# A change to a kernel

A Trainium2 kernel in Tile. Each change is traced through the code before it is run; then its result is given, and at the end why.

## The inputs

From the reference program:

~~~python
D_MODEL = 2048
BATCH = 1
SEQ = 512
DEPTH = 2
DEC_BATCH = 1
DEC_SEQ = 64
PAST_LEN = 128
CHUNK = 64
N_MIXERS = 2
N_A_LAYERS = (DEPTH + 1) // 2
N_B_LAYERS = DEPTH // 2
EPS = 1e-6
NEG_INF = -1e30
A_HEADS = 16
A_HEAD_DIM = D_MODEL // A_HEADS
A_WIDTH = A_HEADS * A_HEAD_DIM
A_LEFT_CHUNKS = 8
A_WINDOW = A_LEFT_CHUNKS * CHUNK
A_BAND = A_WINDOW + CHUNK
REL_CLIP = 128
A_SCALE = A_HEAD_DIM ** -0.5
B_HEADS = 16
B_NOPE = 128
B_ROPE = 64
B_V = 128
B_QK = B_NOPE + B_ROPE
B_Q_RANK = D_MODEL // 4
B_KV_RANK = 512
B_WIDTH = B_HEADS * B_V
B_IN = B_Q_RANK + B_KV_RANK + B_ROPE + B_WIDTH
B_SCALE = B_QK ** -0.5
ROPE_THETA = 10000.0
Q_BLOCK = 128
kernel_name = 'hybrid_chunkband_mla_streaming_step'
_drawn_inputs = setup_inputs
def setup_inputs(seed: int = 0) -> dict:
    key = jax.random.key(seed)
    ks = jax.random.split(key, 26)
    f32 = jnp.float32
    def nrm(k, shape, scale):
        return jax.random.normal(k, shape, f32) * scale
    def gain(k, shape):
        return 1.0 + 0.01 * jax.random.normal(k, shape, f32)
    a_cache = min(A_WINDOW, PAST_LEN)
    na, nb = N_A_LAYERS, N_B_LAYERS
    return {
        'x_prompt': nrm(ks[0], (BATCH, SEQ, D_MODEL), 1.0),
        'x_sample': nrm(ks[1], (DEC_BATCH, DEC_SEQ, D_MODEL), 1.0),
        'cache_a_k': nrm(ks[2], (na, DEC_BATCH, a_cache, A_HEADS, A_HEAD_DIM), 1.0),
        'cache_a_v': nrm(ks[3], (na, DEC_BATCH, a_cache, A_HEADS, A_HEAD_DIM), 1.0),
        'cache_b_ckv': nrm(ks[4], (nb, DEC_BATCH, PAST_LEN, B_KV_RANK), 1.0),
        'cache_b_krope': nrm(ks[5], (nb, DEC_BATCH, PAST_LEN, B_ROPE), 1.0),
        'a_ln': gain(ks[6], (na, D_MODEL)),
        'w_a_in': nrm(ks[7], (na, D_MODEL, 4 * A_WIDTH), D_MODEL ** -0.5),
        'a_q_norm': gain(ks[8], (na, A_HEAD_DIM)),
        'a_k_norm': gain(ks[9], (na, A_HEAD_DIM)),
        'a_rel_bias': nrm(ks[10], (na, A_HEADS, 2 * REL_CLIP + 1), 0.2),
        'w_a_out': nrm(ks[11], (na, A_WIDTH, D_MODEL), A_WIDTH ** -0.5),
        'b_ln': gain(ks[12], (nb, D_MODEL)),
        'w_b_in': nrm(ks[13], (nb, D_MODEL, B_IN), D_MODEL ** -0.5),
        'b_q_a_norm': gain(ks[14], (nb, B_Q_RANK)),
        'w_b_uq': nrm(ks[15], (nb, B_Q_RANK, B_HEADS * B_QK), B_Q_RANK ** -0.5),
        'b_kv_a_norm': gain(ks[16], (nb, B_KV_RANK)),
        'w_b_uk': nrm(ks[17], (nb, B_KV_RANK, B_HEADS * B_NOPE), B_KV_RANK ** -0.5),
        'w_b_uv': nrm(ks[18], (nb, B_KV_RANK, B_HEADS * B_V), B_KV_RANK ** -0.5),
        'b_q_nope_norm': gain(ks[19], (nb, B_NOPE)),
        'b_k_nope_norm': gain(ks[20], (nb, B_NOPE)),
        'b_q_rope_norm': gain(ks[21], (nb, B_ROPE)),
        'b_k_rope_norm': gain(ks[22], (nb, B_ROPE)),
        'w_b_out': nrm(ks[23], (nb, B_WIDTH, D_MODEL), B_WIDTH ** -0.5),
    }
def setup_inputs(seed=0):
    import zlib
    import numpy as np
    out = dict(_drawn_inputs(seed))
    spreads = {}
    factors = {'a_ln': 5.536,
     'a_q_norm': 8.0,
     'a_k_norm': 5.043,
     'a_rel_bias': 4.244,
     'b_ln': 5.72,
     'b_q_a_norm': 8.0,
     'b_kv_a_norm': 5.603,
     'b_q_nope_norm': 8.0,
     'b_k_nope_norm': 8.0,
     'b_q_rope_norm': 8.0,
     'b_k_rope_norm': 6.953,
     'cache_a_k': 8.0,
     'cache_a_v': 8.0}
    for name, (base, spread) in spreads.items():
        noise = np.random.default_rng([zlib.crc32(name.encode()), seed]).standard_normal(out[name].shape)
        drawn = base * np.exp(spread * noise) if base else spread * noise
        out[name] = __import__('jax').numpy.asarray(drawn.astype(out[name].dtype))
    for name, factor in factors.items():
        out[name] = (out[name] * factor).astype(out[name].dtype)
    return out
~~~

## The kernel

This version passes the check below. Parts that the changes do not touch are left out, as marked.

~~~python
import numpy as np
import concourse.bass as bass
import concourse.tile as tile
from concourse import mybir
F32 = mybir.dt.float32
F32R = mybir.dt.float32r
AF = mybir.ActivationFunctionType
ALU = mybir.AluOpType
P = 128
D = 2048
KT = 16
NS = 64
NP = 512
N = NS + NP
NC = 128
NK = NC + N
PK = NC + NS
H = 16
EPS = 1e-6
BIG = 1e30
HUGE = 3e38
A_SCALE = 128 ** -0.5
B_SCALE = 192 ** -0.5
WH = 512
G_LNA, G_LNB, G_CQ, G_CKV, G_AQ, G_AK, G_QN, G_KN, G_QR, G_KR = 0, 16, 32, 36, 40, 41, 42, 43, 44, 45
N_G = 46
class Order:
    def __init__(self, slots):
        self.now = 0.0
        self.free = {t: [0.0] * n for t, n in slots.items()}
        self.streams = []
        self.count = 0
    def spawn(self, rank, gen):
        self.streams.append([rank, self.count, gen, 0.0])
        self.count += 1
        self.streams.sort(key=lambda s: s[:2])
    def ready_at(self, w):
        if w is None:
            return 0.0
        if isinstance(w, str):
            return min(self.free[w])
        if callable(w):
            return 0.0 if w() else None
        return w
# ... lines 45 to 57 left out
    def take(self, tag):
        f = self.free[tag]
        f[f.index(min(f))] = float("inf")
    def give(self, tag, after):
        f = self.free[tag]
        f[f.index(float("inf"))] = self.now + after
class Weights:
    def __init__(self, load, parts, ahead):
        self.load, self.parts, self.ahead = load, list(parts), ahead
        self.next, self.got = 0, []
    def prefetch(self, n):
        while len(self.got) < n and self.next < len(self.parts):
            self.got.append(self.load(*self.parts[self.next]))
            self.next += 1
    def get(self, ahead=None):
        self.prefetch((self.ahead if ahead is None else ahead) + 1)
        return self.got.pop(0)
def build(tc, xT, wa_in, wa_out, wb_in, wuq, wuk, wuqr, wuv, wb_out, kcT, vc, ckvcT, krcT, gains, rtab,
          ident, cosT, sinT, yT, kT, vT, ckvT, krT):
    nc = tc.nc
    nc.scalar.preload_act_table_set("natural_log_exp_and_others")
    with tc.manual_schedule(engines={mybir.EngineType.PE}):
        encoder(tc, xT, wa_in, wa_out, wb_in, wuq, wuk, wuqr, wuv, wb_out, kcT, vc, ckvcT, krcT, gains, rtab,
                ident, cosT, sinT, yT, kT, vT, ckvT, krT)
def encoder(tc, xT, wa_in, wa_out, wb_in, wuq, wuk, wuqr, wuv, wb_out, kcT, vc, ckvcT, krcT, gains, rtab,
            ident, cosT, sinT, yT, kT, vT, ckvT, krT):
    nc = tc.nc
    ACT = nc.scalar
    V = nc.vector
    od_ = Order({"mm": 2, "st": 1, "x": 2})
    def pool(name, bufs=1, side="left", space=None):
        kw = dict(name=name, bufs=bufs)
        if space is None:
            kw["side"] = side
            kw["reuse_waits"] = "tile"
        else:
            kw["space"] = space
        g = tc.tile_pool(**kw)
        return g, g.__enter__()
    def close(g):
        g.__exit__(None, None, None)
    g_d, dram = pool("dram", space=bass.MemoryType.DRAM)
    g_p, psum = pool("psum", space=bass.MemoryType.PSUM)
    g_c, cp = pool("const")
    g_w, wp = pool("weights")
    x1d = dram.tile([D, N], F32, name="x1d")
    od = dram.tile([D, N], F32, name="od")
    qrd = dram.tile([D, N], F32, name="qrd")
    qd = dram.tile([D, N], F32, name="qd")
    def ps_of(tag, name):
        od_.take(tag)
        if tag == "x":
            return psum.tile([P, 512], F32, tag="x", bufs=2, name=name)
        return psum.tile([P, 2, 512], F32, tag=tag, bufs=2 if tag == "mm" else 1, name=name)
    def two(ap):
        return ap.rearrange("p (c n) -> p c n", c=2)
    def matmul(out, lhs, rhs, start, stop, **kw):
        n = rhs.shape[-1]
        if rhs.dtype == F32R:
            od_.now += (n / 2.4 + 3) / 1e3 if n >= 256 else 0.213
        else:
            od_.now += 4 * (n / 2.4 + 2) / 1e3
        nc.tensor.matmul(out, lhs, rhs, start=start, stop=stop, **kw)
    def transpose(out, in_):
        od_.now += 0.109 * in_.shape[-1] / P
        nc.tensor.transpose(out=out, in_=in_, identity=idt)
    idt = cp.tile([P, P], F32, name="idt")
    gn = cp.tile([P, N_G], F32, name="gn")
    nc.gpsimd.dma_start(gn, gains)
    nc.gpsimd.dma_start(idt, ident)
    ones = cp.tile([P, P], F32R, name="ones")
    V.memset(ones.bitcast(F32), 1.0)
    blk = cp.tile([P, P], F32R, name="blk")
    V.memset(blk.bitcast(F32), 0.0)
    V.memset(blk[0:64, 0:64].bitcast(F32), 1.0)
    V.memset(blk[64:128, 64:128].bitcast(F32), 1.0)
    gs = cp.tile([P, 8], F32, name="gs")
    epst = cp.tile([P, 1], F32, name="epst")
    V.memset(epst, EPS)
    onet = cp.tile([P, 1], F32, name="onet")
    V.memset(onet, 1.0)
    def gain(col, to, factor):
        V.tensor_scalar_mul(gs[:, to:to + 1], gn[:, col:col + 1], factor)
        return gs[:, to:to + 1]
    gaq = gain(G_AQ, 0, A_SCALE / 256)
    gak = gain(G_AK, 1, -1.0 / 256)
    gqn = gain(G_QN, 2, B_SCALE / 256)
    gkn = gain(G_KN, 3, -1.0 / 256)
    gqr = gain(G_QR, 4, B_SCALE / 128)
    gkr = gain(G_KR, 5, -1.0 / 128)
    gkva = cp.tile([P, 4], F32, name="gkva")
    V.tensor_scalar_mul(gkva, gn[:, G_CKV:G_CKV + 4], -1.0 / 1024)
    gcq = cp.tile([P, 4], F32, name="gcq")
    V.tensor_scalar_mul(gcq, gn[:, G_CQ:G_CQ + 4], -1.0 / 1024)
    def split(src, hi, lo):
        ACT.copy(hi, src)
        V.tensor_tensor(out=lo, in0=src, in1=hi.bitcast(F32), op=ALU.subtract)
    def split_g(src, col, hi, lo):
        ACT.activation(hi, src, AF.Identity, scale=col)
        V.scalar_tensor_tensor(out=lo, in0=src, scalar=col, in1=hi.bitcast(F32),
                               op0=ALU.mult, op1=ALU.subtract)
    def wload(src, name):
        raw = wp.tile([P, WH], F32, tag="wraw", bufs=WRAW, name=name + "r")
        hi = wp.tile([P, WH], F32R, tag="whi", bufs=WHL, name=name + "h")
        lo = wp.tile([P, WH], F32R, tag="wlo", bufs=WHL, name=name + "l")
        nc.sync.dma_start(raw if len(src.shape) == 2 else raw.rearrange("p (w n) -> p w n", w=src.shape[1]), src)
        split(raw, hi, lo)
        return hi, lo
    def parts_of(w2d, tiles, name, n=4):
        for m in tiles:
            for part in range(n):
                yield w2d[m * P:(m + 1) * P, part * WH:(part + 1) * WH], f"{name}{m}_{part}"
    def mm3(out, lhs, rhs, first, last):
        for j, (a, b) in enumerate(((0, 0), (0, 1), (1, 0))):
            for c in range(len(out)):
                matmul(out[c], lhs[a], rhs[c][b], start=first and j == 0, stop=last and j == 2)
    def proj(ps, ws, xs, width, nkt=KT):
        hh = width // 2
        for kt in range(nkt):
            if kt % 4 == 0:
                hi, lo = ws.get()
            s = slice(kt % 4 * P, kt % 4 * P + P)
            mm3([ps[:, c, :hh] for c in range(2)], (hi[:, s], lo[:, s]),
                [[x[:, c * hh:(c + 1) * hh] for x in xs[kt]] for c in range(2)], kt == 0, kt == nkt - 1)
            yield None
    def two_first(parts):
        parts = list(parts)
        return [parts[j // 2 + j % 2 * 4] for j in range(8)] + parts[8:]
    def both(pss, name, ws, xs, before):
        for m in range(2):
            yield "mm"
            pss.append(ps_of("mm", f"{name}{m}"))
        gens = [proj(ps, ws, xs, N) for ps in pss]
        for kt in range(KT):
            yield from before(kt)
            for g in gens[:1] if kt >= KT - 2 else gens:
                next(g)
                yield None
        yield from gens[1]
    def beside(gen, other, n):
        for j, w in enumerate(gen):
            yield w
            if j % n == 0:
                next(other, None)
    def block_operands(o, o2, pool, name):
        L, R = slice(0, 288), slice(288, 576)
        X = {1: [], 2: [], 3: [], 4: [], 5: [], 6: [], 7: []}
        for j in range(8):
            X[1].append([x[:, L] for x in o2[j]])
            X[2].append([x[:, L] for x in o2[j + 8]])
            X[3].append([x[:, R] for x in o2[j + 8]])
        def put(p, j, src):
            if p == 4:
                hi, lo = [x[:, R] for x in o2[j]]
            else:
                hi = pool.tile([P, 288], F32R, tag="T", bufs=48, name=f"{name}T{p}h{j}")
                lo = pool.tile([P, 288], F32R, tag="T", bufs=48, name=f"{name}T{p}l{j}")
            split(src, hi, lo)
            X[p].append((hi, lo))
        def less(out, a, b):
            V.tensor_tensor(out=out, in0=a, in1=b, op=ALU.subtract)
        def neither(out, a, b):
            V.scalar_tensor_tensor(out=out, in0=a, scalar=-1.0, in1=b, op0=ALU.mult, op1=ALU.subtract)
        def form():
            for j in range(8):
                a, b = o(j)
                less(a[:, L], a[:, L], a[:, R])
                put(5, j, a[:, L])
                less(a[:, R], b[:, R], a[:, R])
                put(7, j, a[:, R])
                neither(b[:, R], b[:, R], a[:, L])
                put(6, j, b[:, R])
                neither(b[:, L], b[:, L], b[:, R])
                late.append(b[:, L])
                yield None
        def last():
            for j in range(8):
                put(4, j, late[j])
        late = []
        return X, form(), last
    SEQ = 5, 1, 2, 6, 4, 7, 3
    def block_weights(w2d, pairs, raw_tile, sum_tile, name):
        def loads():
            for m1, m2 in pairs:
                S = {}
                def block(i, k, c):
                    m, part = (m1, m2)[i - 1], 2 * k - 2 + c
                    return w2d[m * P:(m + 1) * P, part * WH:(part + 1) * WH]
                def add(t, src):
                    nc.gpsimd.dma_start(t, src, accum_op=ALU.add)
                for p in SEQ:
                    for c in range(2):
                        n_ = f"{name}{m1}p{p}{c}"
                        if p == 5:
                            t = S[c] = sum_tile(n_)
                        elif p in (6, 3):
                            t = S[c]
                        else:
                            t = raw_tile(n_)
                        if p in (1, 7):
                            nc.sync.dma_start(t, block(1, 1, c))
                        elif p == 2:
                            nc.sync.dma_start(t, block(1, 2, c))
                        elif p == 4:
                            nc.sync.dma_start(t, block(2, 2, c))
                        elif p == 5:
                            nc.sync.dma_start(t, block(2, 1, c))
                        if p == 5:
                            add(t, block(2, 2, c))
                        elif p == 6:
                            add(t, block(1, 1, c))
                        elif p == 3:
                            add(t, block(1, 2, c))
                        elif p == 7:
                            add(t, block(2, 1, c))
                        yield t, n_
        raws = Ahead(loads(), LOADS)
        for _ in range(14 * len(pairs)):
            src, n_ = raws.get()
            hi = wp.tile([P, WH], F32R, tag="whi", bufs=WHL, name=n_ + "h")
            lo = wp.tile([P, WH], F32R, tag="wlo", bufs=WHL, name=n_ + "l")
            split(src, hi, lo)
            yield hi, lo
    class Ahead:
        def __init__(self, gen, n):
            self.gen, self.n, self.got = gen, n, []
        def fill(self, n):
            while len(self.got) < n:
                x = next(self.gen, None)
                if x is None:
                    break
                self.got.append(x)
        def get(self):
            self.fill(self.n + 1)
            return self.got.pop(0)
    def block_pairs(w2d, X, pairs, raw_tile, sum_tile, residual, out_tile, done, name):
        L, R = slice(0, 288), slice(288, 576)
        ws = Ahead(block_weights(w2d, pairs, raw_tile, sum_tile, name), WHL - 2)
        for m1, m2 in pairs:
            n_ = f"{name}{m1}"
            x1, x2 = residual(m1), residual(m2)
            y1, y2 = out_tile(m1), out_tile(m2)
            for p in SEQ:
                if p == 1:
                    yield "mm"
                    a = ps_of("mm", n_ + "a")[:, 0, :288]
                elif p in (5, 2, 4):
                    yield "x"
                    b = ps_of("x", f"{n_}p{p}")[:, :288]
                if p == 5:
                    c5 = b
                ps = a if p in (1, 6, 7) else c5 if p in (5, 3) else b
                for c in range(2):
                    hi, lo = ws.get()
                    for j in range(4):
                        s = slice(j * P, (j + 1) * P)
                        xh, xl = X[p][4 * c + j]
                        ends = c == 1 and j == 3
                        begins = p not in (6, 7, 3) and c == 0 and j == 0
                        matmul(ps, hi[:, s], xh, begins, False, skip_group_check=True)
                        matmul(ps, hi[:, s], xl, False, False, skip_group_check=True)
                        matmul(ps, lo[:, s], xh, False, ends, skip_group_check=True)
                        yield None
                with tc.high_priority():
                    if p == 7:
                        V.tensor_tensor(out=two(y2), in0=two(y2), in1=ps[:, None, :].to_broadcast((P, 2, 288)),
                                        op=ALU.subtract)
                    else:
                        y, h_, add, op = {5: (y2, R, x2, ALU.subtract), 1: (y1, L, x1, ALU.add),
                                          2: (y1, L, y1, ALU.add), 6: (y1, R, x1, ALU.add),
                                          4: (y2, L, x2, ALU.subtract), 3: (y1, R, y1, ALU.add)}[p]
                        V.tensor_tensor(out=y[:, h_], in0=add[:, h_], in1=ps, op=op)
                if p == 7:
                    od_.give("mm", L_M)
                elif p in (2, 4, 3):
                    od_.give("x", L_M)
            done(m1, y1)
            done(m2, y2)
    def square_sum(acc, src, tp, w, first, name):
        if first:
            ACT.activation(acc, src, AF.Square)
            return
        sq = tp("s1", F32, name + "sq")[:, :w]
        ACT.activation(sq, src, AF.Square)
        V.tensor_tensor(out=acc, in0=acc, in1=sq, op=ALU.add)
    def col_sums(sq, tp, w, ones_ap, name, wait=2.0):
        s2 = tp("s2", F32R, name + "s2")[:, :w]
        s3 = tp("s3", F32R, name + "s3")[:, :w]
        split(sq, s2, s3)
        h = w // 2
        yield od_.now + wait
        yield "st"
        st = ps_of("st", name + "st")
        for j, s in enumerate((s2, s3)):
            for c in range(2):
                matmul(st[:, c, :h], ones_ap, s[:, c * h:(c + 1) * h], start=j == 0, stop=j == 1)
        return st, sq, s2
    def halves(src, tp, w, name):
        a = tp("s1", F32, name + "sq")[:, :w]
        b = tp("s3", F32, name + "s3")[:, :w]
        s = tp("s2", F32R, name + "s2")[:, :w]
        ACT.activation(a[:64, :], src[:64, :], AF.Square)
        ACT.activation(b[:64, :], src[64:, :], AF.Square)
        V.tensor_tensor(out=a[:64, :], in0=a[:64, :], in1=b[:64, :], op=ALU.add)
        ACT.copy(s[:64, :], a[:64, :])
        V.tensor_tensor(out=s[64:, :], in0=a[:64, :], in1=s[:64, :].bitcast(F32), op=ALU.subtract)
        h = w // 2
        yield od_.now + L_HA
        yield "st"
        st = ps_of("st", name + "st")
        for c in range(2):
            matmul(st[:, c, :h], ones, s[:, c * h:(c + 1) * h], start=True, stop=True)
        return st, a, s
    def squares(src, tp, w, ones_ap, name):
        sq = tp("s1", F32, name + "sq")[:, :w]
        ACT.activation(sq, src, AF.Square)
        return (yield from col_sums(sq, tp, w, ones_ap, name, L_SQ))
# ... lines 375 to 396 left out
    def scaled(raw, col, z):
        V.scalar_tensor_tensor(out=raw, in0=raw, scalar=col, in1=z, op0=ALU.mult, op1=ALU.mult)
    def raw_of(ps, tp, w, name):
        raw = tp("raw", F32, name)[:, :w]
        ACT.copy(two(raw), ps[:, :, :w // 2])
        od_.give("mm", L_M)
        return raw
    def gate(ps, rs, dst, tp, name):
        V.tensor_tensor(out=two(dst), in0=ps, in1=two(rs), op=ALU.mult)
        u = tp("s1", F32, name + "u")[:, :N]
        ACT.activation(u, dst, AF.Abs)
        ACT.activation(u, u, AF.Exp, scale=-1.0)
        ACT.activation(u, u, AF.Ln, bias=onet[:, 0:1])
        V.scalar_tensor_tensor(out=u, in0=dst, scalar=0.0, in1=u, op0=ALU.min, op1=ALU.subtract)
        ACT.activation(u, u, AF.Exp)
        V.tensor_tensor(out=dst, in0=dst, in1=u, op=ALU.mult)
    def softmax(s_ps, w, nb, pp, name):
        pr = pp.tile([P, 512], F32, tag="P", bufs=2, name=name + "P")[:, :w]
        sm = pp.tile([P, 4], F32, tag="sm", bufs=4, name=name + "sm")
        V.tensor_tensor_reduce(out=pr, in0=s_ps, in1=nb, op0=ALU.add, op1=ALU.min, scale=1.0,
                               scalar=HUGE, accum_out=sm[:, 0:1])
        od_.give("x", L_X)
        ACT.activation(pr, pr, AF.Exp, bias=sm[:, 0:1], scale=-1.0, accum_out=sm[:, 1:2])
        V.reciprocal(sm[:, 2:3], sm[:, 1:2])
        V.tensor_scalar_mul(pr, pr, sm[:, 2:3])
        return pr
    def attention(score, scored, tailing, nb, nbs, pt, late, pp, name):
# ... lines 424 to 437 left out
        def t_tile(i):
# ... lines 439 to 441 left out
            if i < 0:
                transpose(tps[:, :P], pr[i][:, :P])
                transpose(tps[:NS, P:2 * P], pr[i][:, P:PK])
                pts = pp.tile([P, 2 * NS], F32, tag="pts", bufs=1, name=name + "pts")
# ... lines 446 to 489 left out
    def make_pt(pp):
        pt = []
        for x in "hl":
            t = pp.tile([P, 13, P], F32R, name="pt" + x)
            V.memset(t[:, 11, :].bitcast(F32), 0.0)
            pt.append(t)
        return pt
    g_t1, t1 = pool("t1")
    g_o, op_ = pool("oa")
    g_at, ap_ = pool("atta", side="right")
    def tpa(tag, dt, name):
        return ap_.tile([P, N], dt, tag=tag, bufs={"acc": 1, "s1": S1A, "s2": S2A, "s3": S3A, "raw": 3}.get(tag, 2), name=name)
# ... lines 502 to 506 left out
    def load_x(kt):
        x = op_.tile([P, N], F32, tag="o", bufs=16, name=f"x{kt}")
        xs.append(x)
        nc.sync.dma_start(x, xT[kt * P:(kt + 1) * P, :])
        hi = t1.tile([P, N], F32R, tag="hl", bufs=32, name=f"hh{kt}")
        lo = t1.tile([P, N], F32R, tag="hl", bufs=32, name=f"hl{kt}")
        split_g(x, gn[:, G_LNA + kt:G_LNA + kt + 1], hi, lo)
        h.append((hi, lo))
# ... lines 515 to 517 left out
    EX = ap_.tile([P, N], F32, name="EX")
    rs = ap_.tile([P, N], F32, name="rs")
    ptA = make_pt(ap_)
    nbA = []
    for i in range(2):
        t = ap_.tile([P, 512], F32, name=f"nbA{i}")
# ... lines 524 to 527 left out
    def stats_a(acc):
        st = yield from col_sums(acc, tpa, N, ones, "lna", L_LN)
        z = rnorm(st, D, N, keep=EX)
        V.tensor_scalar_mul(rs, z, -0.5 / D)
        state["ln"] = od_.now + L_RS
    def head_a(hd):
        n_ = f"a{hd}"
        got = {}
        def qk_chain(which, ps):
            col = gak if which else gaq
            raw = raw_of(ps, tpa, N, f"{n_}raw{which}")
            if which:
                kc = ap_.tile([P, NC], F32, tag="kc", bufs=2, name=n_ + "kc")
                nc.sync.dma_start(kc, kcT[hd * P:(hd + 1) * P, :])
            yield lambda: state["ln"]
            st = yield from halves(raw, tpa, N, f"{n_}{which}")
# ... lines 544 to 547 left out
            if which == 0:
                hi = ap_.tile([P, N], F32R, tag="qh", bufs=1, name=n_ + "qh")
                lo = ap_.tile([P, N], F32R, tag="ql", bufs=1, name=n_ + "ql")
                split(raw, hi, lo)
            else:
                nc.gpsimd.dma_start(kT[hd * P:(hd + 1) * P, :], raw)
                hi = ap_.tile([P, NK], F32R, tag="kh", bufs=1, name=n_ + "kh")
                lo = ap_.tile([P, NK], F32R, tag="kl", bufs=1, name=n_ + "kl")
# ... lines 556 to 559 left out
        def v_chain(pss, tag):
            yield lambda: state["ln"]
            vt = tpa("raw", F32, n_ + "vt")
            for j, ps in enumerate(pss):
# ... lines 564 to 566 left out
                od_.give(tag, L_M)
            nc.gpsimd.dma_start(vT[hd * P:(hd + 1) * P, :], vt)
            vs = ap_.tile([P, 2, P], F32, tag="vs", bufs=2, name=n_ + "vs")
            nc.sync.dma_start(vs[:, 0, :], vc[hd * P:(hd + 1) * P, :])
            yield max(od_.now, state["ln"]) + 2.0
            yield "x"
            tps = ps_of("x", n_ + "vts")
            transpose(tps[:NS, :P], vt[:, :NS])
            V.tensor_copy(vs[:NS, 1, :], tps[:NS, :P])
            od_.give("x", L_X)
            yield "x"
            tps = ps_of("x", n_ + "vtp")
            for i in range(4):
                transpose(tps[:, i * P:(i + 1) * P], vt[:, NS + i * P:NS + (i + 1) * P])
            vh = ap_.tile([P, 512], F32R, tag="vh", bufs=1, name=n_ + "vh")
            vl = ap_.tile([P, 512], F32R, tag="vl", bufs=1, name=n_ + "vl")
            split(tps, vh, vl)
            od_.give("x", L_T)
            got["v"] = vh, vl, vs
        def g_chain(ps):
            sg = op_.tile([P, N], F32, tag="o", bufs=16, name=n_ + "sg")
            if hd == 0:
                ACT.copy(two(sg), ps)
                od_.give("st", L_M)
                ps = two(sg)
            yield lambda: state["ln"]
            gate(ps, rs, sg, tpa, n_)
            if hd > 0:
                od_.give("mm", L_M)
            got["g"] = sg, max(od_.now, state["ln"]) + L_G
        def bias():
            T = ap_.tile([P, 256], F32, tag="T", bufs=2, name=n_ + "T")
            nc.sync.dma_start(T, rtab[hd * P:(hd + 1) * P, :])
            nb = nbA[hd % 2]
            nbs = ap_.tile([P, PK], F32, tag="nbs", bufs=1, name=n_ + "nbs")
            V.tensor_scalar(out=nb[:, 256:], in0=T, scalar1=T[:, 0:1], scalar2=-1.0,
                            op0=ALU.subtract, op1=ALU.mult)
            V.tensor_copy(nbs, nb[:, 256:256 + PK])
            V.memset(nb[0:64, 448:], BIG)
            return nb, nbs
        def attend():
            yield lambda: 0 in got and 1 in got
            (qh, ql), (kh, kl) = got[0], got[1]
            nb, nbs = bias()
            def score(out, q0, k0, n):
                mm3([out], (qh[:, q0:q0 + P], ql[:, q0:q0 + P]), [(kh[:, k0:k0 + n], kl[:, k0:k0 + n])],
                    True, True)
            def scored():
                state["scored"] = hd
            def late():
                if "v" not in got or "g" not in got:
                    return None
                vh, vl, vs = got["v"]
                return ([lambda kt, t=t: t[:, kt * P:(kt + 1) * P] for t in (vh, vl)],
                        vs[:, 0, :], vs[:NS, 1, :], got["g"])
            yield from attention(score, scored, lambda: None, nb, nbs, ptA, late, ap_, n_)
            oA[hd] = got["g"][0]
        od_.spawn(0, attend())
        if hd == 0:
            pq, pk, pg = (ps_of(tag, f"{n_}p{x}") for tag, x in (("mm", "q"), ("mm", "k"), ("st", "g")))
            pv = [ps_of("x", f"{n_}pv{c}") for c in range(2)]
            outs = [[p[:, c, :288] for c in range(2)] for p in (pq, pk)] + [[p[:, :288] for p in pv]]
            outs.append([pg[:, c, :288] for c in range(2)])
            acc = tpa("acc", F32, "lna_acc")
            for kt in range(KT):
                hi, lo = ws.get(3)
                for w in range(4):
                    s = slice(w * P, (w + 1) * P)
                    mm3(outs[w], (hi[:, s], lo[:, s]), [[x[:, c * 288:(c + 1) * 288] for x in h[kt]] for c in range(2)],
                        kt == 0, kt == KT - 1)
                yield None
                if kt + 4 < KT:
                    load_x(kt + 4)
                square_sum(acc, xs[kt], tpa, N, kt == 0, f"lna{kt}")
            od_.spawn(1, qk_chain(0, pq))
            od_.spawn(1, qk_chain(1, pk))
            od_.spawn(1, v_chain([p[:, None, :288] for p in pv], "x"))
            od_.spawn(1, g_chain(pg[:, :, :288]))
            od_.spawn(1, stats_a(acc))
            return
        for which in range(4):
            yield "mm"
            ps = ps_of("mm", f"{n_}p{which}")
            yield from proj(ps, ws, h, N)
            if which < 2:
                od_.spawn(1, qk_chain(which, ps))
            elif which == 2:
                od_.spawn(1, v_chain([ps[:, :, :288]], "mm"))
            else:
                od_.spawn(1, g_chain(ps[:, :, :288]))
    oA = [None] * H
    def layer_a():
        for hd in range(H):
            yield from head_a(hd)
        state["in"] = True
    def heads_a(kt):
        for j in range(kt, min(kt + 3, H)):
            if o2[j] is None:
                if j > kt and oA[j] is None:
                    break
                yield lambda: oA[j] is not None
                hi = t1.tile([P, N], F32R, tag="hl", bufs=32, name=f"oh{j}")
                lo = t1.tile([P, N], F32R, tag="hl", bufs=32, name=f"ol{j}")
                split(oA[j], hi, lo)
                o2[j] = hi, lo
    wo = Weights(wload, two_first(parts_of(wa_out, range(4), "wao")), 3)
    first = []
    def out_first_a():
        yield lambda: state["in"]
        yield from both(first, "ao", wo, o2, heads_a)
    od_.spawn(5, layer_a())
    od_.spawn(6, out_first_a())
    od_.run()
    close(g_at)
    g_T, Tp = pool("blocksa", side="right")
    X, form_a, last_a = block_operands(lambda j: (oA[j], oA[j + 8]), o2, Tp, "ao")
    g_ao, aop = pool("aout", side="right")
    def tpo(tag, dt, name):
        return aop.tile([P, N], dt, tag=tag, bufs=1 if tag in ("s1", "acc") else 2, name=name)
    acc = tpo("acc", F32, "lnb_acc")
    def raw_a(name):
        return op_.tile([P, WH], F32, tag="o", bufs=16, name=name)
    def residual_a(m):
        xr = tpo("xr", F32, f"xr{m}")
        nc.sync.dma_start(xr, xT[m * P:(m + 1) * P, :])
        return xr
    def done_a(m, x1):
        nc.gpsimd.dma_start(x1d[m * P:(m + 1) * P, :], x1)
        square_sum(acc, x1, tpo, N, m == 0, f"lnb{m}")
    def out_a():
        for m in range(4):
            xr = residual_a(m)
            if m < 2:
                ps = first[m]
            else:
                yield "mm"
                ps = ps_of("mm", f"ao{m}")
                yield from beside(proj(ps, wo, o2, N), form_a, 4)
            x1 = tpo("x1", F32, f"x1_{m}")
            V.tensor_tensor(out=two(x1), in0=ps[:, :, :288], in1=two(xr), op=ALU.add)
            od_.give("mm", L_M)
            done_a(m, x1)
        last_a()
        yield from block_pairs(wa_out, X, [(m, m + 1) for m in range(4, KT, 2)], raw_a, raw_a, residual_a,
                               lambda m: tpo("x1", F32, f"x1_{m}"), done_a, "ao")
    od_.spawn(5, out_a())
    od_.run()
    close(g_o)
    close(g_t1)
    g_b, bp = pool("keepb")
    rs = bp.tile([P, N], F32, name="rsb")
    ckv = [(bp.tile([P, NK], F32R, name=f"ckvh{m}"), bp.tile([P, NK], F32R, name=f"ckvl{m}")) for m in range(4)]
    KR = (bp.tile([P, NK], F32R, name="KRh"), bp.tile([P, NK], F32R, name="KRl"))
    sh_b, sl_b = (bp.tile([P, N], F32R, tag="sg", bufs=SGB, name=f"lnb_s{j}") for j in range(2))
    split(acc, sh_b, sl_b)
    close(g_ao)
    close(g_T)
    g_x1, x1p = pool("x1", side="right")
    g_l, lp = pool("lat")
    g_r, lrp = pool("latraw")
    def tpl(tag, dt, name):
        if tag == "raw":
            return lrp.tile([P, N], dt, tag=tag, bufs=RAWB, name=name)
        bufs = {"s1": SB, "s2": SB, "s3": S3}.get(tag, 1)
        return lp.tile([P, N], dt, tag=tag, bufs=bufs, name=name)
    h = []
    for m in range(KT):
        x1 = tpl("raw", F32, f"bx{m}")
        nc.sync.dma_start(x1, x1d[m * P:(m + 1) * P, :])
        hi = x1p.tile([P, N], F32R, tag="x1", bufs=32, name=f"bh{m}")
        lo = x1p.tile([P, N], F32R, tag="x1", bufs=32, name=f"bl{m}")
        split_g(x1, gn[:, G_LNB + m:G_LNB + m + 1], hi, lo)
        h.append((hi, lo))
    cq = [(lp.tile([P, N], F32R, name=f"cqh{m}"), lp.tile([P, N], F32R, name=f"cql{m}")) for m in range(4)]
    EX = lp.tile([P, N], F32, name="EXb")
    cos = lp.tile([P, N], F32, name="cos")
    sin = lp.tile([P, N], F32, name="sin")
    nc.gpsimd.dma_start(cos, cosT)
    nc.gpsimd.dma_start(sin, sinT)
    flag = {"ln": False, "cq": False, "ckv": 0, "scored": -1, "gates": 0, "heads": 0, "rot": 0, "prepared": 0, "tail": -1}
    gates, heads, vals = {}, {}, {}
    raws = []
    def stats_b():
        yield od_.now + L_LB
        yield "st"
        st = ps_of("st", "lnb_st")
        for j, s in enumerate((sh_b, sl_b)):
            for c in range(2):
                matmul(st[:, c, :288], ones, s[:, c * 288:(c + 1) * 288], start=j == 0, stop=j == 1)
        z = rnorm((st, lp.tile([P, N], F32, tag="s1", bufs=SB, name="lnb_t"), sl_b), D, N, keep=EX)
        V.tensor_scalar_mul(rs, z, -0.5 / D)
        flag["ln"] = True
    def rope(x, name):
        sw = tpl("sw", F32, name + "sw")
        for j in range(4):
            i = j ^ 1
            nc.sync.dma_start(sw[j * 32:(j + 1) * 32, :], x[i * 32:(i + 1) * 32, :])
        V.tensor_tensor(out=x, in0=x, in1=cos, op=ALU.mult)
        V.tensor_tensor(out=sw, in0=sw, in1=sin, op=ALU.mult)
        V.tensor_tensor(out=x, in0=x, in1=sw, op=ALU.add)
    cq_acc = lp.tile([P, N], F32, name="cq_acc")
    ckv_acc = lp.tile([P, N], F32, name="ckv_acc")
    def q_latent(m, ps):
        raw = raw_of(ps, tpl, N, f"cqraw{m}")
        raws.append(raw)
        square_sum(cq_acc, raw, tpl, N, m == 0, f"cq{m}")
        if m < 3:
            return
        mine = raws[:]
        raws.clear()
        yield lambda: flag["ln"]
        st = yield from col_sums(cq_acc, tpl, N, ones, "cq", 6.0)
        z = rnorm(st, 512, N, base=EX, coef=512 * EPS / D)
        for j in range(4):
            scaled(mine[j], gcq[:, j:j + 1], z)
            split(mine[j], *cq[j])
        yield od_.now + L_CQ
        flag["cq"] = True
    def kv_latent(m, ps):
        raw = raw_of(ps, tpl, N, f"ckvraw{m}")
        raws.append(raw)
        square_sum(ckv_acc, raw, tpl, N, m == 0, f"ckv{m}")
        cc = lp.tile([P, NC], F32, tag="cc", bufs=1, name=f"cc{m}")
        nc.sync.dma_start(cc, ckvcT[m * P:(m + 1) * P, :])
        split(cc, ckv[m][0][:, :NC], ckv[m][1][:, :NC])
        if m < 3:
            return
        st = yield from col_sums(ckv_acc, tpl, N, ones, "ckv", 6.0)
        z = rnorm(st, 512, N, base=EX, coef=512 * EPS / D)
        for j in range(4):
            scaled(raws[j], gkva[:, j:j + 1], z)
            nc.gpsimd.dma_start(ckvT[j * P:(j + 1) * P, :], raws[j])
            split(raws[j], ckv[j][0][:, NC:], ckv[j][1][:, NC:])
    def rotary_key(ps):
        raw = raw_of(ps, tpl, N, "krraw")
        st = yield from squares(raw, tpl, N, blk, "kr")
        scaled(raw, gkr, rnorm(st, 64, N, base=EX, coef=64 * EPS / D))
        rope(raw, "kr")
        nc.gpsimd.dma_start(krT, raw[:64, :])
        split(raw, KR[0][:, NC:], KR[1][:, NC:])
        cc = lp.tile([P, NC], F32, tag="cc", bufs=1, name="krc")
        nc.sync.dma_start(cc, krcT)
        split(cc, KR[0][:, :NC], KR[1][:, :NC])
    def gate_of(hd, ps, tp):
        yield lambda: flag["ln"]
        sg = bp.tile([P, N], F32, tag="sg", bufs=SGB, name=f"g{hd}sg")
        gate(ps[:, :, :288], rs, sg, tp, f"g{hd}")
        od_.give("mm", L_M)
        gates[hd] = sg, od_.now + L_G
    def latents():
        ws = Weights(wload, parts_of(wb_in, LAT, "wb"), LAHEAD)
        for m in LAT:
            yield "mm"
            ps = ps_of("mm", f"lat{m}")
            yield from proj(ps, ws, h, N)
            od_.spawn(1, q_latent(m, ps) if m < 4 else kv_latent(m - 4, ps) if m < 8 else rotary_key(ps)
                      if m == 8 else gate_of(m - 9, ps, tpl))
    def queries():
        order = []
        for pr in range(8):
            order += parts_of(wuqr, [pr], "wr", 1)
            order += parts_of(wuq, [2 * pr, 2 * pr + 1], "wq", 1)
        wr = Weights(wload, order, 1)
        wr.prefetch(1)
        yield lambda: flag["cq"]
        for n in range(24):
            pr, j = n // 3, n % 3
            yield lambda: flag["rot"] >= n - DEEP
            yield "mm"
            ps = ps_of("mm", f"u{n}")
            yield from proj(ps, wr, cq, N, 4)
            od_.spawn(1, query_chain(2 * pr + j - 1, ps) if j else rotary_chain(pr, ps))
    def query_chain(hd, ps):
        n_ = f"q{hd}"
        raw = raw_of(ps, tpl, N, n_ + "raw")
        st = yield from squares(raw, tpl, N, ones, n_)
        scaled(raw, gqn, rnorm(st, P, N))
        nc.gpsimd.dma_start(qd[hd * P:(hd + 1) * P, :], raw)
        yield od_.now + L_CH
        flag["rot"] += 1
    def rotary_chain(pr, ps):
        n_ = f"r{pr}"
        raw = raw_of(ps, tpl, N, n_ + "raw")
        st = yield from squares(raw, tpl, N, blk, n_)
        scaled(raw, gqr, rnorm(st, 64, N))
        rope(raw, n_)
        hi = tpl("qrh", F32R, n_ + "hi")
        lo = tpl("qrl", F32R, n_ + "lo")
        split(raw, hi, lo)
        for j in range(2):
            a = slice(j * 64, j * 64 + 64)
            r0 = (2 * pr + j) * P
            nc.sync.dma_start(qrd[r0:r0 + 64, :], hi[a, :].bitcast(F32))
            nc.sync.dma_start(qrd[r0 + 64:r0 + 128, :], lo[a, :].bitcast(F32))
        yield od_.now + L_CH
        flag["rot"] += 1
    od_.spawn(0, stats_b())
    od_.spawn(5, latents())
    od_.spawn(3, queries())
    od_.run()
    close(g_r)
    close(g_l)
    g_h, hp = pool("headsb")
    def tph(tag, dt, name):
        return hp.tile([P, NK], dt, tag=tag, bufs={"s1": S1H, "s2": S2H, "s3": 1}.get(tag, 2), name=name)
    mask = hp.tile([P, 512], F32, name="mask")
    V.memset(mask, 0.0)
    V.memset(mask[0:64, 448:], BIG)
    ptB = make_pt(hp)
    o2, since = [None] * H, [0.0] * H
    def gates_b():
        ws = Weights(wload, parts_of(wb_in, range(11, 25), "wb"), 1)
        for hd in range(2, H):
            yield lambda: flag["heads"] >= hd - GA
            yield "mm"
            ps = ps_of("mm", f"g{hd}")
            for _ in proj(ps, ws, h, N):
                flag["gates"] += hd == H - 1
                yield None
            yield lambda: flag["heads"] >= hd - SGB + 1
            od_.spawn(2, gate_of(hd, ps, tph))
    def prepare():
        order = []
        for hd in range(H):
# ... lines 891 to 903 left out
    def values_of(pr, w):
        n_ = f"v{pr}"
        VH = hp.tile([P, 4, 256], F32R, tag="VH", bufs=2, name=n_ + "VH")
        VL = hp.tile([P, 4, 256], F32R, tag="VL", bufs=2, name=n_ + "VL")
        VS = hp.tile([P, 2, 256], F32, tag="VS", bufs=2, name=n_ + "VS")
# ... lines 909 to 926 left out
    def key_chain(hd, ps):
        n_ = f"b{hd}k"
        raw = raw_of(ps, tph, NK, n_ + "raw")
        st = yield from halves(raw, tph, NK, n_)
        t0 = od_.now
        scaled(raw, gkn, rnorm(st, P, NK))
        yield lambda: flag["scored"] >= hd - 1
        hi = hp.tile([P, NK], F32R, tag="kh", bufs=1, name=n_ + "h")
        lo = hp.tile([P, NK], F32R, tag="kl", bufs=1, name=n_ + "l")
        split(raw, hi, lo)
        yield max(t0 + L_RN, od_.now + L_SP)
        got[hd, 1] = hi, lo
    def fetch():
        for hd in range(H):
            n_ = f"b{hd}q"
            raw = hp.tile([P, N], F32, tag="qf", bufs=1, name=n_ + "f")
            nc.gpsimd.dma_start(raw, qd[hd * P:(hd + 1) * P, :])
            yield lambda: flag["scored"] >= hd - 1
            qr = hp.tile([P, N], F32R, tag="QR", bufs=1, name=n_ + "QR")
            nc.gpsimd.dma_start(qr, qrd[hd * P:(hd + 1) * P, :])
            hi = hp.tile([P, N], F32R, tag="qh", bufs=1, name=n_ + "h")
            lo = hp.tile([P, N], F32R, tag="ql", bufs=1, name=n_ + "l")
# ... lines 949 to 951 left out
    def attend_one(hd):
        yield lambda: (hd, 0) in got and (hd, 1) in got and flag["tail"] >= hd - 1
        yield from attend(hd)
    def attend(hd):
        n_ = f"b{hd}"
        (qh, ql, qr), (kh, kl) = got[hd, 0], got[hd, 1]
        def score(out, q0, k0, n):
            mm3([out], (qh[:, q0:q0 + P], ql[:, q0:q0 + P]), [(kh[:, k0:k0 + n], kl[:, k0:k0 + n])], True, False)
            matmul(out, qr[:, q0:q0 + P], KR[0][:, k0:k0 + n], start=False, stop=False)
            matmul(out, qr[:, q0:q0 + P], KR[1][:, k0:k0 + n], start=False, stop=True)
        def scored():
            flag["scored"] = hd
        def tailing():
            flag["tail"] = hd
        def late():
            if hd // 2 not in vals or hd not in gates:
                return None
            VH, VL, VS = vals[hd // 2]
            c0 = (hd % 2) * P
            return ([lambda kt, t=t: t[:, kt, c0:c0 + P] for t in (VH, VL)], VS[:, 0, c0:c0 + P],
                    VS[:NS, 1, c0:c0 + P], gates[hd])
        yield from attention(score, scored, tailing, mask, mask[:, :PK], ptB, late, hp, n_)
        flag["heads"] = hd + 1
        sg = gates[hd][0]
        nc.gpsimd.dma_start(od[hd * P:(hd + 1) * P, :], sg)
        if hd >= H - DIRECT:
            yield lambda: flag["gates"] == KT and o2[hd - 1] is not None
            out_split(hd, sg)
    def out_split(kt, o):
        hi = x1p.tile([P, N], F32R, tag="x1", bufs=32, name=f"boh{kt}")
        lo = x1p.tile([P, N], F32R, tag="x1", bufs=32, name=f"bol{kt}")
        split(o, hi, lo)
        o2[kt] = hi, lo
        since[kt] = od_.now
    def reload(kt):
        o = tph("s1", F32, f"bo{kt}")[:, :N]
        nc.sync.dma_start(o, od[kt * P:(kt + 1) * P, :])
        out_split(kt, o)
    def reloads():
        for j in range(H - DIRECT):
            yield lambda: flag["gates"] > j and flag["heads"] > j
            reload(j)
            yield od_.now + L_RE
    def heads_in(kt):
        yield lambda: o2[kt] is not None
        yield since[kt] + 4.0
    wo = Weights(wload, two_first(parts_of(wb_out, range(4), "wbo")), 3)
    first = []
    def out_first():
        yield lambda: flag["gates"] == KT
        yield from both(first, "bo", wo, o2, heads_in)
# ... lines 1003 to 1011 left out
    close(g_b)
    g_bo, bo = pool("bout")
    def raw_b(name):
        return bo.tile([P, WH], F32, tag="o", bufs=16, name=name)
    def residual_b(m):
        xr = bo.tile([P, N], F32, tag="xr", bufs=2, name=f"bxr{m}")
        nc.sync.dma_start(xr, x1d[m * P:(m + 1) * P, :])
        return xr
    def out_tile_b(m):
        return bo.tile([P, N], F32, tag="y", bufs=2, name=f"by{m}")
    def done_b(m, y):
        nc.gpsimd.dma_start(yT[m * P:(m + 1) * P, :], y)
    def pair_b(j):
        t = []
        for kt in (j, j + 8):
            t.append(bo.tile([P, N], F32, tag="o", bufs=16, name=f"bf{kt}"))
            nc.gpsimd.dma_start(t[-1], od[kt * P:(kt + 1) * P, :])
        return t
    oB = Ahead((pair_b(j) for j in range(8)), 5)
# ... lines 1031 to 1053 left out
L_G, L_CQ, L_M, L_V, L_LN, L_HA, L_LB = 5.8, 10.0, 1.5, 5.0, 5.0, 8.0, 4.0
ATT = "t0 s2 t1 s3 o-1 t2 t3"
DIRECT, GA, WRAW, WHL, SGB, DEEP, VA, LOADS = 2, 2, 3, 5, 2, 2, 2, 3
LAT = (0, 1, 2, 3, 8, 4, 5, 6, 7, 9, 10)
LAHEAD = 1
RAWB, SB, S1H, S2H, S3 = 7, 4, 3, 1, 1
S1A, S2A, S3A, L_RS = 3, 2, 1, 5.0
L_SQ, L_RN, L_SP, L_X, L_SM, L_T, L_RE, L_CH, L_ST = 7.0, 11.5, 4.6, 2.3, 3.5, 2.9, 1.2, 4.0, 4.0
_OUTS = [("yT", (D, N)), ("kT", (D, N)), ("vT", (D, N)), ("ckvT", (512, N)), ("krT", (64, N))]
def lay_out(x_prompt, x_sample, cache_a_k, cache_a_v, cache_b_ckv, cache_b_krope, a_ln, w_a_in, a_q_norm, a_k_norm,
# ... lines 1064 to 1066 left out
    def tiles(w, width=P):
        k, m = w.shape
        return c(np.asarray(w).reshape(k // P, P, m // width, width).transpose(2, 1, 0, 3).reshape(
            m // width * P, k // P * width))
# ... lines 1071 to 1085 left out
    f["krcT"] = c(np.tile(np.asarray(cache_b_krope)[0, 0].T, (2, 1)))
    def cols(v):
        return np.asarray(v)[0].reshape(-1, P).T
    def twice(v):
        return np.tile(np.asarray(v)[0], 2)[:, None]
# ... lines 1091 to 1104 left out
def kernel(**inputs):
# ... lines 1106 to 1109 left out
    args = {k: nc.dram_tensor(k, a.shape, F32, kind="ExternalInput").ap() for k, a in arrays.items()}
    for k, s in _OUTS:
        args[k] = nc.dram_tensor(k, s, F32, kind="ExternalOutput").ap()
# ... lines 1113 to 1115 left out
    def tok(a):
        return np.ascontiguousarray(a[:, :NS].T)[None], np.ascontiguousarray(a[:, NS:].T)[None]
# ... lines 1118 to 1122 left out
    def heads(a):
        return a.reshape(1, 1, a.shape[1], H, P)
    return yp, ys, heads(kp), heads(vp), cp[None], rp[None], heads(ks), heads(vs), cs[None], rs[None]
~~~

## The check

Each version is built for the chip and then run in the instruction-level simulator with its race detector on. The run must end, and the outputs must be finite and agree with the reference within bounds. A version can fail by a data race, a semaphore race, a deadlock, NaN or inf, wrong values, a read of memory that it has not written, or a refusal by the build. The simulator fills memory that was never written with NaN and refuses most reads of bytes that still belong to an earlier tile. Tile gives a tile its slot at its first write; tiles of one tag take their slots in the order in which the code first writes them, while other ready work may be reordered; a deadlock over slots is found when the kernel is built. The race detector takes semaphore waits and drains, with what follows from them, as order. Queue order serves between TensorE's matmuls and transposes, except in the row-tile case below; on another engine it does not order a compute instruction's write after an earlier compute instruction's read, whatever the distance. It also counts as data races, when nothing orders them, two engines on one PSUM bank and 32-partition quadrant, reads included; two matmuls from different row tiles of one tiling mode into one bank and quadrant; and two Pool instructions in which different Q7 cores both read or both write the same 16 partitions, the cores being counted from each operand's start partition. A wait on an engine's compute instruction covers its earlier compute instructions. Most reads of SBUF or PSUM bytes last written under another tensor's name are refused, padding included.

## Change 1, to the kernel above

~~~diff
--- before.py
+++ after.py
@@ -210,8 +210,8 @@
             if p == 4:
                 hi, lo = [x[:, R] for x in o2[j]]
             else:
-                hi = pool.tile([P, 288], F32R, tag="T", bufs=48, name=f"{name}T{p}h{j}")
-                lo = pool.tile([P, 288], F32R, tag="T", bufs=48, name=f"{name}T{p}l{j}")
+                hi = pool.tile([P, 288], F32R, tag=f"T{p}", bufs=16, name=f"{name}T{p}h{j}")
+                lo = pool.tile([P, 288], F32R, tag=f"T{p}", bufs=16, name=f"{name}T{p}l{j}")
             split(src, hi, lo)
             X[p].append((hi, lo))
         def less(out, a, b):
@@ -724,15 +724,19 @@
     g_x1, x1p = pool("x1", side="right")
     g_l, lp = pool("lat")
     g_r, lrp = pool("latraw")
+    turn = [3]
+    for j in range(RAWB):
+        lrp.tile([P, 1], F32, tag=f"raw{j}", bufs=1, name=f"raw{j}")
     def tpl(tag, dt, name):
         if tag == "raw":
-            return lrp.tile([P, N], dt, tag=tag, bufs=RAWB, name=name)
+            turn[0] += 1
+            return lrp.tile([P, N], dt, tag=f"raw{turn[0] % RAWB}", bufs=1, name=name)
         bufs = {"s1": SB, "s2": SB, "s3": S3}.get(tag, 1)
         return lp.tile([P, N], dt, tag=tag, bufs=bufs, name=name)
     h = []
     for m in range(KT):
         x1 = tpl("raw", F32, f"bx{m}")
-        nc.sync.dma_start(x1, x1d[m * P:(m + 1) * P, :])
+        nc.gpsimd.dma_start(x1, x1d[m * P:(m + 1) * P, :])
         hi = x1p.tile([P, N], F32R, tag="x1", bufs=32, name=f"bh{m}")
         lo = x1p.tile([P, N], F32R, tag="x1", bufs=32, name=f"bl{m}")
         split_g(x1, gn[:, G_LNB + m:G_LNB + m + 1], hi, lo)
~~~

### Trace

1. The hunks, in order.
   - `put`: tag "T" with 48 slots becomes T5, T6 and T7 with 16 each, `[P, 288]` F32R.
   - `lrp`: seven `[P, 1]` tiles declare tags raw0 to raw6, and `turn = [3]` is added.
   - `tpl("raw")`: a tile is bound to `raw{turn % 7}` with `bufs=1`, instead of any of 7 slots.
   - `bx` loads move from the SP queue to the Pool queue.

2. Does a `T` tag run short? `put` allocates for p = 5, 7 and 6; p = 4 takes `o2[j]`. `form` runs j = 0 to 7 with one hi and one lo each, so 16 tiles per tag. T5 gets `T5h0` to `T5l7`, and no tile needs a reused slot. Bytes are 3·16·288·4 = 55296, equal to 48·288·4. Closed.

3. Do the Pool loads read x1d safely? x1d was written by `nc.gpsimd.dma_start(x1d[...], x1)` in `done_a`. Queue placement alone would order nothing, as the Trainium skill says of two DMAs through one engine. Both accesses name the tile x1d, so Tile puts a completion wait between them. The load is plain F32 to F32, legal on Pool. Closed.

4. Do the placeholders matter? They are never written or read, and a tile takes its slot at its first write, so they should hold nothing. Each tag's size is its largest tile, 576·4 = 2304 bytes, and seven of them equal the old pool. Closed on the printed rules.

5. Rotation by hand. `turn` goes to 4 for `bx0` (raw4), 5 for `bx1`, 10 for `bx6` (raw3), 11 for `bx7` (raw4 again) and 19 for `bx15` (raw5). Each `bx` is released by its `split_g`, with no PE work, so these turn over. Next, cq0 to cq3 take turns 20 to 23 (raw6, raw0, raw1, raw2) and krraw takes 24 (raw3).

6. Who holds tiles long? `raws.append(raw)` keeps ckvraw0 until `kv_latent` with m = 3 reaches `split(raws[j], ...)`, after the projection of ckv3 and its `col_sums`. A query raw is short-lived. Old demand was four ckv raws plus the queries allowed by `flag["rot"] >= n - DEEP`, three at a time: 4 + 3 = 7 = RAWB. Any freed slot served the next tile. Now a tile must wait for the one exactly seven turns earlier.

7. Can seven raws pass between ckvraw0 and the end of ckv3? `od_.spawn(5, latents())` and `od_.spawn(3, queries())` order the streams; `s[:2]` sorts rank 3 first. `run` is left out, so the exact choice is not seen. One latent projection costs 16·6·0.123 = 11.8 µs, a query's 4·6·0.123 = 3.0 µs. With T the end of cq3, `col_sums` waits 6.0 and `L_CQ` adds 10.0, so `flag["cq"]` is set near T+16. By then kr is finished and ckv0 is under way. Queries r0, q0 and q1 then enter between ckv0's steps, as the second "mm" slot allows.

8. Middle trip. r0 takes turn 25 (raw4), q0 26 (raw5), and q1 and ckvraw0 about 27 and 28 (raw6, raw0). raw6's former holder cq0 is already released by the cq chain, so these pass. A query chain lasts roughly 7 (`L_SQ`) plus 4 (`L_CH`) beyond its projection, so three queries finish per some 15 µs. That leaves PE about 6 µs in 15 for latents, so each ckv projection spans about five queries. By turn 35 only ckv1 has probably finished. Turn 35 is raw0, that of ckvraw0 (28).

9. What follows there? The query's `ACT.copy(two(raw), ...)` needs raw0 and waits for the split of ckvraw0. That split needs ckv3's matmuls. The query's own `col_sums` matmuls, reading data derived from this copy, stand earlier on PE, which `tc.manual_schedule(engines={mybir.EngineType.PE})` holds to code order. PE thus waits for ACT, ACT for the slot, and the slot for a later PE instruction. If ckvraw0 had turn 27 the same happens at turn 34; the starting value 3 does not alter the distance of seven.

10. Could a schedule escape? Only if `run` issues ckv0 to ckv3 nearly without queries between. The ranks and the 4 + 3 sizing speak against this. After ckv3, rotations of three short-lived query raws would close.

11. Weighing: hunk 1, the placeholders and the queue change close. The fixed rotation makes a query's raw wait for a ckv raw whose release lies behind that query on PE. The forecast is a slot deadlock, found at build; the unseen `run` is the remaining doubt.

Verdict before the run: it deadlocks (chance of passing: 17 in 100).

### Result

The version deadlocked.

~~~text
DeadlockException: Deadlock detected!
Tile q6raw_14987 (needed by I-14988, InstTensorCopy from kernel.py::401) is waiting for a slot of tag 'raw1' of pool 'latraw' (bufs=1); all of that tag's slots are held by ckvraw0_14486.
Tile wq9_0h_15184 (needed by I-15187, InstTensorCopy from kernel.py::153) is waiting for a slot of tag 'whi' of pool 'weights' (bufs=5); all of that tag's slots are held by wb6_0h_14870, wb6_1h_15078, wb6_2h_15159, wq8_0h_15115, wr4_0h_15012.
Tile wq10_0r_15336 (needed by I-15339, InstDMACopy from kernel.py::163) is waiting for a slot of tag 'wraw' of pool 'weights' (bufs=3); all of that tag's slots are held by wb6_3r_15305, wq9_0r_15183, wr5_0r_15267.
If the tiles on a line above must be live at the same time, raise bufs= for their tag or give some of them another tag.
  line 1117, in kernel: with tile.TileContext(nc) as tc:
~~~

## Trying a fix

Step 9 found this fault. Here ckvraw0 is turn 29 and q6raw turn 36, both raw1; the whi and wraw lines follow. Separate rotations are one cure: cq and ckv raws on raw0 to raw3, krraw and query raws on raw4 to raw6.

~~~diff
--- before.py
+++ after.py
@@ -725,11 +725,12 @@
     g_l, lp = pool("lat")
     g_r, lrp = pool("latraw")
-    turn = [3]
+    turn = {}
     for j in range(RAWB):
         lrp.tile([P, 1], F32, tag=f"raw{j}", bufs=1, name=f"raw{j}")
     def tpl(tag, dt, name):
         if tag == "raw":
-            turn[0] += 1
-            return lrp.tile([P, N], dt, tag=f"raw{turn[0] % RAWB}", bufs=1, name=name)
+            base, size = {"b": (0, RAWB), "c": (0, 4)}.get(name[0], (4, RAWB - 4))
+            turn[size] = turn.get(size, -1) + 1
+            return lrp.tile([P, N], dt, tag=f"raw{base + turn[size] % size}", bufs=1, name=name)
         bufs = {"s1": SB, "s2": SB, "s3": S3}.get(tag, 1)
         return lp.tile([P, N], dt, tag=tag, bufs=bufs, name=name)
~~~

The ckv raws now follow only cq raws, whose chain should be issued before ckvraw0. Query raws follow krraw or the query three earlier, and `DEEP` leaves at most two earlier queries unfinished. The loads of x1d keep all seven tags, and the pool's bytes are unchanged. The risks are the left-out `run` finishing query chains out of order, and a fault in the later phases that the deadlock hid. Both look small. Chance of passing: 86 in 100.

The patched version passed the check.

The run confirms that two rotations for the raws after the `bx` tiles are enough in the simulator; no chip ran the patched version. It cures the fault, and gives up the single rotation over seven tags. One slip: "Query raws follow krraw or the query three earlier" fails for `r0` and `q0`, which follow `bx12` and `bx13`. That chains finish in order rests on the left-out `run`. Holding queries back until the ckv raws are split should also remove this wait, but that was not run.

## Why change 1 failed

A single-buffer tag makes each tile wait for that tag's previous holder, so the holder's release must not depend on PE work placed behind the waiting tile's own. The check's slot rules and `tc.manual_schedule`, which keeps PE in code order, give this. Before the change, `tag="raw", bufs=RAWB` let a query raw take any released slot of seven, while `DEEP` held the queries back. The PE link is read from the code; the message does not name it.

On a chip. The build stops while the instructions are being ordered, so no program exists and nothing reaches a chip.

The trace in hindsight. The forecast was right, by the right cause: steps 6 and 9 decided it. Step 8: "Turn 35 is raw0, that of ckvraw0 (28)" is false; the message gives `raw1`, so turns 29 and 36. Step 9's "needs raw0" repeats this; the distance of seven stands. Step 8's "about five queries" fails its own figures: 11.8 / 6 × 3 is 5.9, and six query raws lie between the two tiles. "By turn 35 only ckv1 has probably finished" also misses: by the count, no `ckvraw1` had been bound even at turn 36. Steps 7, 8 and 10 rested on `run`, which is left out; the result settles that queries do run between the ckv projections. The patched version's pass bears out that hunk 1, the placeholders and the Pool loads, all kept in it, do not fail the check.

To carry over. When tiles of a shared tag are given fixed single-buffer tags in rotation, compare each tile's lifetime with one full turn: a long-lived tile can block a short-lived one whose own work must come before its release, though other slots are free.
